# A change to a kernel

A Trainium2 kernel in Tile. Each change is traced through the code before it is run; then its result is given, and at the end why.

## The inputs

From the reference program:

~~~python
D_MODEL = 1024
BATCH = 1
SEQ = 2048
DEPTH = 1
N_MIXERS = 4
EXPAND = 2
EXP_WIDTH = EXPAND * D_MODEL
CHUNK = 128
GM_HEADS = 8
GM_HEAD_DIM = EXP_WIDTH // GM_HEADS
CONV_WIDTH = 31
SHORT_CONV_WIDTH = 3
POOL_WINDOWS = (2, 4, 8, 16)
POOL_GROUP = EXP_WIDTH // len(POOL_WINDOWS)
EPS = 1e-6
N_GM = (DEPTH + 3) // N_MIXERS
N_CV = (DEPTH + 2) // N_MIXERS
N_SC = (DEPTH + 1) // N_MIXERS
N_PL = DEPTH // N_MIXERS
kernel_name = "hybrid_interleaved_conv_pool_gmlp_encoder"
_first_inputs = setup_inputs
_narrow_inputs = setup_inputs
~~~

The reference program's inputs, by name, type and shape:

~~~text
x: float32 [1, 2048, 1024]
c: float32 [1, 1024]
norm_g: float32 [1, 1024]
ada_w: float32 [1, 1024, 3072]
ada_b: float32 [1, 3072]
gm_w_in: float32 [1, 1024, 6144]
gm_ln_g: float32 [1, 2048]
gm_ln_b: float32 [1, 2048]
gm_sp_w: float32 [1, 8, 128, 128]
gm_sp_b: float32 [1, 8, 128]
gm_w_out: float32 [1, 2048, 1024]
cv_w_in: float32 [0, 1024, 6144]
cv_dw_w: float32 [0, 31, 2048]
cv_dw_b: float32 [0, 2048]
cv_ln_g: float32 [0, 2048]
cv_ln_b: float32 [0, 2048]
cv_w_out: float32 [0, 2048, 1024]
sc_w_in: float32 [0, 1024, 8192]
sc_conv_w: float32 [0, 3, 2048]
sc_w_out: float32 [0, 2048, 1024]
pl_w_in: float32 [0, 1024, 4096]
pl_w: float32 [0, 4, 512, 512]
pl_b: float32 [0, 4, 512]
pl_scale: float32 [0, 2048]
pl_w_out: float32 [0, 2048, 1024]
final_g: float32 [1024]
~~~

## The kernel

This version passes the check below. Parts that the changes do not touch are left out, as marked.

~~~python
from contextlib import ExitStack
from functools import partial
import concourse.bass as bass
import concourse.tile as tile
from concourse import mybir
from concourse.masks import make_identity
from concourse._compat import with_exitstack
F32 = mybir.dt.float32
F32R = mybir.dt.float32r
BF16 = mybir.dt.bfloat16
AF = mybir.ActivationFunctionType
ALU = mybir.AluOpType
PSUM = bass.MemoryType.PSUM
DRAM = bass.MemoryType.DRAM
P = 128
EPS = 1e-6
@with_exitstack
def kernel_body(
    ctx: ExitStack,
    tc: tile.TileContext,
    x: bass.AP,
    c: bass.AP,
# ... lines 23 to 33 left out
):
    nc = tc.nc
    T, D = x.shape
    E = w_out.shape[0]
    H = sp_w.shape[0]
    NB = 2
    TB = T // NB
    HT = TB // 2
    NCH = TB // P
    KD = D // P
    KH = KD // 2
    KE = E // P
    FU = E // H
    FB = 512
    NDB = D // FB
    NF = 2
    NP = 5
    const = ctx.enter_context(tc.tile_pool(name="const", bufs=1))
    spool = ctx.enter_context(tc.tile_pool(name="spool", bufs=1))
    wraw = ctx.enter_context(tc.tile_pool(name="wraw", bufs=1))
    whp = ctx.enter_context(tc.tile_pool(name="whp", bufs=4))
    wlp = ctx.enter_context(tc.tile_pool(name="wlp", bufs=4))
    stat = ctx.enter_context(tc.tile_pool(name="stat", bufs=1, side="right"))
    small = ctx.enter_context(tc.tile_pool(name="small", bufs=2, side="right"))
    cp = ctx.enter_context(tc.tile_pool(name="cp", bufs=15, side="right"))
    acc = ctx.enter_context(tc.tile_pool(name="acc", bufs=6, space=PSUM))
    aux = ctx.enter_context(tc.tile_pool(name="aux", bufs=2, space=PSUM))
    dram = ctx.enter_context(tc.tile_pool(name="dram", bufs=1, space=DRAM))
    def acc_bank(name):
        return acc.tile([P, 512], F32, tag="acc", name=name)
    def aux_bank(name):
        return aux.tile([P, 512], F32, tag="aux", name=name)
    A11, A12, A22, S1, S2, S3, S4 = range(7)
    v_dram = [dram.tile([P, NCH, FB], F32, name=f"v_dram{j}") for j in range(H // 2)]
    g_dram = [
        [dram.tile([P, 2, NB, HT], F32, name=f"g_dram{i}_{j}") for j in range(H // 2)]
        for i in range(7)
    ]
    h_dram = dram.tile([P, KD, TB], F32, name="h_dram")
    hs_dram = {
        i: [dram.tile([P, HT], F32, name=f"hs_dram{i}_{k}") for k in range(KH)]
        for i in range(3, 7)
    }
    c1_dram = [dram.tile([P, HT], F32, name=f"c1_dram{i}") for i in range(4 + NP)]
    c11_dram = [dram.tile([P, HT], F32, name=f"c11_dram{j}") for j in range(NP)]
    gate_dram = dram.tile([1, D], F32, name="gate_dram")
    addt_dram = dram.tile([P, KE, P], F32, name="addt_dram")
    mhalf = const.tile([P, NCH], F32, name="mhalf")
    mscale = const.tile([P, KD], F32, name="mscale")
    mshift = const.tile([P, KD], F32, name="mshift")
    c_act = const.tile([P, KD], F32, name="c_act")
    lm = const.tile([P, NCH], F32, name="lm")
    lr = const.tile([P, NCH], F32, name="lr")
    mv = const.tile([P, NCH, 2], F32, name="mv")
    lncols = const.tile([P, 2 * KE], F32, name="lncols")
    R_LG, R_LB = 0, KE
    nc.vector.memset(mhalf, -0.5)
    ident = const.tile([P, P], F32, name="ident")
    make_identity(nc, ident)
    ones = const.tile([P, P], F32, name="ones")
    nc.vector.memset(ones, 1.0)
    rows = const.tile([P, P], F32, name="rows")
    spT = const.tile([P, H, P], F32, name="spT")
    n_stat = NCH * (H // 2) * 6
    stats = stat.tile([P, n_stat + 16], F32, name="stats")[:, :n_stat].rearrange(
        "p (n i s) -> p n i s", n=NCH, s=6
    )
    ones_r = stat.tile([P, P], F32R, name="ones_r")
    nc.scalar.activation(ones_r, ones, AF.Copy)
    cols = stat.tile([P, 4 * KD], F32, name="cols")
    ssq = stat.tile([P, 44, 2], F32, name="ssq")
# ... lines 105 to 110 left out
    def rstd_of(ss, n, name):
        r = small.tile([P, n], F32, tag="rstd", name=name)
        m = small.tile([P, n], F32, tag="rstd_in", name=name + "_m")
        nc.vector.tensor_scalar(m, ss, 1.0 / D, EPS, op0=ALU.mult, op1=ALU.add)
        nc.gpsimd.tensor_tensor(r, m, mhalf[:, :n], op=ALU.pow)
        return r
    def normalize_steps(xt, name):
        sq = c_tile(f"sq_{name}", (P, D), BF16)
        ss = small.tile([P, 1], F32, tag="ss", name=f"ss_{name}")
        nc.scalar.activation(sq, xt, AF.Square, accum_out=ss)
        r = rstd_of(ss, 1, f"r_{name}")
        yield
        nc.vector.tensor_scalar(xt, xt, r, None, op0=ALU.mult)
        yield
    def normalize_x(xt, name):
        for _ in normalize_steps(xt, name):
            pass
    def split(hi, lo, src):
        nc.scalar.activation(hi, src, AF.Copy)
        nc.vector.tensor_tensor(lo, src, hi.bitcast(F32), op=ALU.subtract)
    def split_w(src, name, shape=(P, KH, P)):
        hi = whp.tile(list(shape), F32R, tag="hi", name=f"hi_{name}")
        lo = wlp.tile(list(shape), F32R, tag="lo", name=f"lo_{name}")
        split(hi, lo, src)
        return hi, lo
    def mm3(ps, sh, sl, mh, ml, first, last):
        nc.tensor.matmul(ps, lhsT=sh, rhs=mh, start=first, stop=False)
        nc.tensor.matmul(ps, lhsT=sh, rhs=ml, start=False, stop=False)
        nc.tensor.matmul(ps, lhsT=sl, rhs=mh, start=False, stop=last)
    def c_tile(name, shape=(P, HT), dt=F32):
        return cp.tile(list(shape), dt, tag="c", name=name)
    S = [[None] * KH for _ in range(7)]
    def s_slot(i, k, part, dt, name, shape=(P, HT)):
        return spool.tile(list(shape), dt, tag=f"s{part}{i}_{k}", name=name)
    def put(b, i, k, src):
        hi = s_slot(i, k, "h", F32R, f"sh_{b}_{i}_{k}")
        lo = s_slot(i, k, "l", F32R, f"sl_{b}_{i}_{k}")
        split(hi, lo, src)
        S[i][k] = (hi, lo)
    def strassen_sums(a11, a12, a21, a22, t3, t1, t2, t4, store):
        for i, t, p, q, o in (
            (S3, t3, a11, a21, ALU.subtract), (S1, t1, a21, a22, ALU.add),
            (S2, t2, t1, a11, ALU.subtract), (S4, t4, a12, t2, ALU.subtract),
        ):
            nc.vector.tensor_tensor(t, p, q, op=o)
            store(i, t)
    R_C, R_G, R_SH, R_SC, NR = 0, KD, 2 * KD, 3 * KD, 4 * KD
    def mod_load(pool, j):
        if j % 3 == 2:
            aw = pool.tile([P, 2, KD, P], F32, tag="aw", name=f"aw_{j}")
        else:
            aw = wraw.tile([P, 2, KD, P], F32, tag=f"raw{j % 3}", name=f"aw_{j}")
        for s in range(2):
            nc.sync.dma_start(aw[:, s], ada_v[:, :, s * D + j * P:s * D + (j + 1) * P])
        return aw
    def mod_sum(j, aw):
        am = s_slot(A22, j % KH, "hl"[j // KH], F32, f"am_{j}", (P, 2, 2, P))
        for k in range(KD):
            a, ck = am[:, k % 2], c_act[:, k:k + 1]
            if k < 2 and j:
                nc.scalar.activation(a, aw[:, :, k, :], AF.Copy, scale=ck)
            elif k < 2:
                nc.vector.tensor_scalar(a, aw[:, :, k, :], ck, None, op0=ALU.mult)
            else:
                nc.vector.scalar_tensor_tensor(a, aw[:, :, k, :], ck, a, op0=ALU.mult, op1=ALU.add)
            if k in (3, 5, 6):
                yield None
        nc.vector.tensor_tensor(am[:, 0], am[:, 0], am[:, 1], op=ALU.add)
        pm = aux_bank(f"pm_{j}")
        for s in (1, 0):
            nc.tensor.matmul(
                pm[:, s:s + 1], lhsT=am[:, 0, s, :], rhs=ones[:, 0:1], start=True, stop=True
            )
        yield pm
    def mod_cols(cols, j, pm):
        nc.vector.tensor_tensor(
            mscale[:, j:j + 1], pm[:, 1:2], cols[:, R_SC + j:R_SC + j + 1], op=ALU.add
        )
        nc.vector.tensor_scalar(
            mscale[:, j:j + 1], mscale[:, j:j + 1], 1.0, cols[:, R_G + j:R_G + j + 1],
            op0=ALU.add, op1=ALU.mult,
        )
        nc.vector.tensor_tensor(
            mshift[:, j:j + 1], pm[:, 0:1], cols[:, R_SH + j:R_SH + j + 1], op=ALU.add
        )
    def modulate(out, src, k):
        nc.scalar.activation(
            out, src, AF.Identity, bias=mshift[:, k:k + 1], scale=mscale[:, k:k + 1]
        )
    def load_half(pool, m):
        tiles = []
        for ch in range(HT // P):
            xt = pool.tile([P, D], F32, tag="x", name=f"x_{m}_{ch}", bufs=4)
            t0 = m * HT + ch * P
            nc.sync.dma_start(xt, x[t0:t0 + P, :])
            tiles.append(xt)
        return tiles
    def transpose_half(tiles, m, k, bank):
        ps = bank(f"psx_{m}_{k}")
        for ch, xt in enumerate(tiles):
            nc.tensor.transpose(ps[:, ch * P:(ch + 1) * P], xt[:, k * P:(k + 1) * P], ident)
        return ps
    def first_load(k):
        r = slice(k * P, (k + 1) * P)
        i = S1 if k < KH else S2
        wv = s_slot(i, k % KH, "h", F32, f"wfv_{k}")
        nc.sync.dma_start(wv, w_in[r, E:E + FB])
        wu = s_slot(i, k % KH, "l", F32, f"wfu_{k}", (P, NF, P))
        nc.sync.dma_start(
            wu, w_in[r, 0:NF * FU].rearrange("p (j f) -> p j f", f=FU)[:, :, 0:P]
        )
        return wv, wu
    def first_split(k, raws):
        return split_w(raws[0], f"wfv_{k}", (P, FB)), split_w(raws[1], f"wfu_{k}", (P, NF, P))
    class Unit:
        def __init__(self, b, kind, j):
            self.b, self.kind, self.j = b, kind, j
            self.name = f"{b}_{kind}_{j}"
            self.c11 = self.c12 = self.u2 = self.raw = None
            self.saved = b == 0 and kind == "u" and j < NP
            self.func = AF.Silu if kind == "z" else AF.Gelu_apprx_tanh
        def load(self):
            tag = "raw0" if self.kind == "u" else "raw1"
            raw = wraw.tile([P, KD, FU], F32, tag=tag, name=f"raw_{self.name}")
            nc.sync.dma_start(raw, wq[self.kind][:, :, self.j * FU:(self.j + 1) * FU])
            self.raw = raw
            self.b11, self.b12 = raw[:, 0:KH, 0:P], raw[:, 0:KH, P:FU]
            self.b21, self.b22 = raw[:, KH:KD, 0:P], raw[:, KH:KD, P:FU]
        def prod(self, i, w, name):
            hi, lo = w
            ps = acc_bank(f"{name}_{self.name}")
            for k in range(KH):
                mm3(ps, hi[:, k, :], lo[:, k, :], *S[i][k], k == 0, k == KH - 1)
            return ps
        def tile(self, name):
            return c_tile(f"{name}_{self.name}")
        def finish(self, t):
            nc.scalar.activation(t, t, self.func)
        def add(self, ps, t, out=None):
            nc.vector.tensor_tensor(t if out is None else out, ps, t, op=ALU.add)
        def first(self, ps1, ps2):
            if ps2 is None:
                self.c1 = self.tile("c1")
                nc.scalar.activation(self.c1, ps1, AF.Copy)
                nc.sync.dma_start(c1_dram[4 + self.j], self.c1)
            else:
                t = self.tile("c11")
                self.add(ps2, self.c1, t)
                self.finish(t)
                nc.sync.dma_start(c11_dram[self.j], t)
        def ahead_load(self):
            c0 = self.j * FU
            self.ahead = []
            for r in range(2):
                t = c_tile(f"wa_{r}_{self.name}", (P, KH, P))
                nc.sync.dma_start(t, wq["u"][:, r * KH:(r + 1) * KH, c0:c0 + P])
                self.ahead.append(t)
        def weights(self, p, k=0):
            def sub(t, s):
                nc.vector.tensor_tensor(t, s, t, op=ALU.subtract)
            n = f"{p}_{self.name}"
            if self.saved and p in ("p1", "p2"):
                return split_w(self.ahead[p == "p2"], n)
            if p == "p1":
                return split_w(self.b11, n)
            sub(self.b11, self.b12 if p == "p5" else self.b22)
            w = split_w(self.b11, n)
            if p == "p6":
                sub(self.b11, self.b21)
                sub(self.b12, self.b22)
            return w
        def multiply(self, p, k, w):
            if self.saved and p == "p1":
                self.first(self.prod(A11, w, p), None)
            elif self.saved and p == "p2":
                self.first(None, self.prod(A12, w, p))
            elif p == "p1":
                self.p1(w)
            elif p == "p5":
                self.p5(w)
            else:
                self.p6(w)
        def p1(self, w=None):
            self.c1 = self.tile("c1")
            if self.saved:
                nc.sync.dma_start(self.c1, c1_dram[4 + self.j])
            else:
                ps = self.prod(A11, w or self.weights("p1"), "p1")
                nc.scalar.activation(self.c1, ps, AF.Copy)
        def p5(self, w=None):
            self.ps5 = self.prod(S1, w or self.weights("p5"), "p5")
        def p6(self, w=None):
            ps = self.prod(S2, w or self.weights("p6"), "p6")
            self.u2 = self.c1 if self.saved else self.tile("u2")
            self.u4 = self.tile("u4")
            self.add(ps, self.c1, self.u2)
            self.add(self.ps5, self.u2, self.u4)
        def p3(self):
            w = split_w(self.b22, f"b22_{self.name}")
            ps = self.prod(S4, w, "p3")
            self.c12 = self.tile("c12")
            self.add(ps, self.u4, self.c12)
            self.finish(self.c12)
        def p7(self):
            w = split_w(self.b12, f"t3_{self.name}")
            ps = self.prod(S3, w, "p7")
            self.c22 = self.tile("c22") if self.c12 is None else self.u4
            self.add(ps, self.u4, self.c22)
            self.finish(self.c22)
            self.add(ps, self.u2)
        def p4(self):
            w = split_w(self.b11, f"t4_{self.name}")
            ps = self.prod(A22, w, "p4")
            self.add(ps, self.u2)
            self.finish(self.u2)
        def p2(self):
            if self.saved:
                self.c11 = self.tile("c11")
                nc.sync.dma_start(self.c11, c11_dram[self.j])
                return
            w = split_w(self.b21, f"b21_{self.name}")
            ps = self.prod(A12, w, "p2")
            self.c11 = self.c1
            self.add(ps, self.c1)
            self.finish(self.c11)
        def parts(self):
            return {(0, 0): self.c11, (0, 1): self.c12, (1, 0): self.u2, (1, 1): self.c22}
    class Group:
        LEFT = {"p1": A11, "p2": A12, "p5": S1, "p6": S2, "p3": S4, "p7": S3, "p4": A22}
        def __init__(self, b, g):
            self.b, self.g = b, g
            self.name = f"{b}_v_{g}"
            self.q, self.c1, self.u4, self.left = {}, {}, {}, {}
            self.spilled = b == 0 and g == 1
        def load(self, r, f, slot):
            pool = wraw if slot[0] == "r" else vp
            t = pool.tile([P, KH, FB], F32, tag=slot, name=f"b{r}{f}_{self.name}", bufs=1)
            c0 = E + (2 * self.g + f) * FB
            nc.sync.dma_start(t, w_k[:, r * KH:(r + 1) * KH, c0:c0 + FB])
            self.q[r, f] = t
        def weights(self, p, k):
            def sub(t, s):
                nc.vector.tensor_tensor(t, s, t, op=ALU.subtract)
            b11, b12, b21, b22 = [
                self.q[rf][:, k] if rf in self.q else None
                for rf in ((0, 0), (0, 1), (1, 0), (1, 1))
            ]
            if p == "p5":
                sub(b11, b12)
            elif p == "p6":
                sub(b11, b22)
            elif p == "p3":
                sub(b12, b22)
            w = {"p2": b21, "p3": b22, "p7": b12}.get(p, b11)
            hl = split_w(w, f"{p}_{k}_{self.name}", (P, FB))
            if p == "p6":
                sub(b11, b21)
            return hl
# ... lines 369 to 382 left out
        def evict(self, p, ch, ps):
            def tile(name):
                return c_tile(f"{name}_{ch}_{self.name}", (P, FB))
            def add(t, s, o=None):
                nc.vector.tensor_tensor(t if o is None else o, t, s, op=ALU.add)
            if p == "p1":
                self.c1[ch] = tile("c1")
                nc.scalar.activation(self.c1[ch], ps, AF.Copy)
                if self.spilled:
                    nc.sync.dma_start(c1_dram[ch], self.c1[ch])
            elif p == "p2":
                t = tile("c11")
                add(self.c1[ch], ps, t)
                self.finish(0, 0, ch, t)
            elif p == "p5":
                self.u4[ch] = tile("u4")
                nc.scalar.activation(self.u4[ch], ps, AF.Copy)
            elif p == "p6":
                add(self.c1[ch], ps)
                add(self.u4[ch], self.c1[ch])
            elif p == "p3":
                t = tile("c12")
                add(self.u4[ch], ps, t)
                self.finish(0, 1, ch, t)
            elif p == "p7":
                add(self.u4[ch], ps)
                self.finish(1, 1, ch, self.u4[ch])
                add(self.c1[ch], ps)
            else:
                add(self.c1[ch], ps)
                self.finish(1, 0, ch, self.c1[ch])
        def finish(self, m, f, ch, t):
            i, n = 2 * self.g + f, m * (HT // P) + ch
            nc.scalar.activation(t, t, AF.Gelu_apprx_tanh)
            nc.vector.bn_stats(stats[:, n, i, :], t)
            nc.sync.dma_start(v_dram[i][:, n, :], t)
            self.left[n] = self.left.get(n, 2) - 1
            if self.g and not self.left[n]:
                nc.vector.bn_aggr(mv[:, n, :], stats[:, n])
    def project_v(seq, hook, right=()):
        steps = [
            (n, g, p, k)
            for n, (g, p) in enumerate(seq) for k in range(KH if isinstance(g, Group) else 1)
        ]
        right = list(right)
        for i, (n, g, p, k) in enumerate(steps):
            for _, g2, p2, k2 in steps[len(right):i + 4]:
                right.append(g2.weights(p2, k2))
            g.multiply(p, k, right[i])
            if i + 1 == len(steps) or steps[i + 1][0] > n:
                hook(n)
    def load_v(b, j, mv, lr):
        vt = vp.tile([P, NCH, FU], F32, tag=f"v{j % 2}", name=f"vn_{b}_{j}", bufs=1)
        nc.sync.dma_start(vt, v_dram[j // 2][:, :, j % 2 * FU:(j % 2 + 1) * FU])
        for ch in range(NCH):
            nc.scalar.activation(
                vt[:, ch, :], vt[:, ch, :], AF.Identity, bias=lm[:, ch:ch + 1],
                scale=lr[:, ch:ch + 1],
            )
        at = vp.tile([P, 2, P], F32, tag="at", name=f"at_{b}_{j}")
        nc.sync.dma_start(at, addt_dram[:, 2 * j:2 * j + 2, :])
        return vt, at
# ... lines 445 to 448 left out
        pm = (acc_bank if spare else aux_bank)(f"pmix_{n}")
# ... lines 450 to 465 left out
        def store(i, t):
            nc.sync.dma_start(g_dram[i][u.j // 2][:, u.j % 2, u.b], t)
# ... lines 468 to 475 left out
    def prepare_ln():
        lrows = c_tile("lrows", (P, P))
        nc.sync.dma_start(lrows[0:KE, :], ln_g.rearrange("o (k p) -> (o k) p", p=P))
        nc.sync.dma_start(lrows[KE:2 * KE, :], ln_b.rearrange("o (k p) -> (o k) p", p=P))
        yield
        ps = aux_bank("ps_lrows")
        nc.tensor.transpose(ps[:, :2 * KE], lrows[:2 * KE, :], ident[:2 * KE, :2 * KE])
        nc.vector.tensor_copy(lncols, ps[:, :2 * KE])
    def prepare_spatial(g):
# ... lines 485 to 492 left out
        ps = aux_bank(f"ps_sp_{g}")
# ... lines 494 to 499 left out
        ps = aux_bank(f"ps_rs_{g}")
        sum_rows(ps, spT[:, 4 * g:4 * g + 4, :].rearrange("p h q -> p (h q)"), f"rs_{g}")
        at = vp.tile([P, 4, 2, P], F32, tag="hx", name=f"addt_{g}", bufs=1)
# ... lines 503 to 513 left out
    def sum_rows(ps, src, name):
        hi, lo = c_tile(f"sh_{name}", dt=F32R), c_tile(f"sl_{name}", dt=F32R)
        split(hi, lo, src)
        for n, t in enumerate((hi, lo)):
            nc.tensor.matmul(ps, lhsT=ones_r, rhs=t, start=n == 0, stop=n == 1)
    def prepare_gate(n, gate_sum):
        k, db = divmod(n, NDB)
        sl = slice(db * FB, (db + 1) * FB)
        gw = c_tile(f"gw_{n}", (P, FB))
        nc.sync.dma_start(gw, ada_v[:, k, 2 * D + db * FB:2 * D + (db + 1) * FB])
        ck = c_act[:, k:k + 1]
        if k == 0:
            nc.vector.tensor_scalar(gate_sum[:, sl], gw, ck, None, op0=ALU.mult)
        else:
            nc.vector.scalar_tensor_tensor(
                gate_sum[:, sl], gw, ck, gate_sum[:, sl], op0=ALU.mult, op1=ALU.add
            )
    def finish_gate(gate_sum):
        for b in range(NDB):
            ps = aux_bank(f"ps_gate_{b}")
            sl = slice(b * FB, (b + 1) * FB)
            grow = c_tile(f"grow_{b}")
            nc.sync.dma_start(grow[0:1, :], ada_b[:, 2 * D + b * FB:2 * D + (b + 1) * FB])
            sum_rows(ps, gate_sum[:, sl], f"gate_{b}")
            nc.vector.tensor_tensor(grow[0:1, :], ps[0:1, :], grow[0:1, :], op=ALU.add)
            nc.sync.dma_start(gate_dram[:, sl], grow[0:1, :])
    def prepare_h(tp):
        xt = vp.tile([P, D], F32, tag="hx", name=f"x_1_{tp}", bufs=1)
        t0 = TB + tp * P
        nc.sync.dma_start(xt, x[t0:t0 + P, :])
        yield
        normalize_x(xt, f"1_{tp}")
        yield
        for i in range(KD // 4):
            ps = aux_bank(f"psh_{tp}_{i}")
            ht = c_tile(f"ht_{tp}_{i}", (P, 4, P))
            for kk in range(4):
                k = 4 * i + kk
                nc.tensor.transpose(ps[:, kk * P:(kk + 1) * P], xt[:, k * P:(k + 1) * P], ident)
            for kk in range(4):
                modulate(ht[:, kk, :], ps[:, kk * P:(kk + 1) * P], 4 * i + kk)
            nc.sync.dma_start(h_dram[:, 4 * i:4 * i + 4, tp * P:(tp + 1) * P], ht)
        yield
    def prepare_sums(k):
        t = []
        for r, kk in ((0, k), (0, k + KH), (1, k), (1, k + KH)):
            t.append(c_tile(f"hq_{kk}_{r}"))
            nc.sync.dma_start(t[-1], h_dram[:, kk, r * HT:(r + 1) * HT])
        t.append(c_tile(f"hq_{k}_s"))
        strassen_sums(
            *t[:4], t[4], t[2], t[0], t[1],
            lambda i, s: nc.sync.dma_start(hs_dram[i][k], s),
        )
    fresh = {}
    def refill(i):
        fresh[i] = []
        for k in range(KH):
            hi = s_slot(i, k, "h", F32R, f"sh_1_{i}_{k}")
            lo = s_slot(i, k, "l", F32R, f"sl_1_{i}_{k}")
            if i < S1:
                kk = k + (KH if i else 0)
                src = h_dram[:, kk, HT:] if i == A22 else h_dram[:, kk, :HT]
            else:
                src = hs_dram[i][k]
            raw = lo.bitcast(F32)
            nc.sync.dma_start(raw, src)
            fresh[i].append((hi, lo))
    def split_fresh(i):
        for k, (hi, lo) in enumerate(fresh.pop(i)):
            split(hi, lo, lo.bitcast(F32))
            S[i][k] = (hi, lo)
    def layer_norm():
        nc.vector.tensor_scalar(lm, mv[:, :, 1], EPS, None, op0=ALU.add)
        nc.gpsimd.tensor_tensor(lr, lm, mhalf, op=ALU.pow)
        nc.vector.tensor_scalar(lm, mv[:, :, 0], -1.0, None, op0=ALU.mult)
        nc.gpsimd.tensor_tensor(lm, lm, lr, op=ALU.mult)
    groups = [[Group(b, g) for g in range(2)] for b in range(NB)]
    units = [Unit(b, kind, j) for b in range(NB) for j in range(H) for kind in "uz"]
    NU = len(units) // NB
    with tc.tile_pool(name="start", bufs=1) as st:
        nc.sync.dma_start(rows[R_C:R_C + KD, :], c.rearrange("o (k p) -> (o k) p", p=P))
        nc.sync.dma_start(
            rows[R_G:R_G + KD, :], norm_g.rearrange("o (k p) -> (o k) p", p=P)
        )
        nc.sync.dma_start(
            rows[R_SH:R_SH + 2 * KD, :],
            ada_b[:, 0:2 * D].rearrange("o (k p) -> (o k) p", p=P),
        )
        ps_r = aux_bank("ps_rows")
        nc.tensor.transpose(ps_r[:, :NR], rows[:NR, :], ident[:NR, :NR])
        nc.scalar.activation(c_act, ps_r[:, R_C:R_C + KD], AF.Silu)
        nc.vector.tensor_copy(cols, ps_r[:, :NR])
        aws, wf, pm = {}, {}, {}
        for k in range(2):
            aws[k] = mod_load(st, k)
        xh = load_half(st, 0)
        for k in range(3):
            if k == 2:
                aws[k] = mod_load(st, k)
            wf[k] = first_load(k)
        a1, first = [], []
        firsts = [units[2 * j] for j in range(NF)]
        v0, v1 = groups[0]
        spun = acc_bank("spun")
        def spin(n):
            for _ in range(n):
                nc.tensor.matmul(spun[:, :P], lhsT=ident, rhs=ident, start=True, stop=True)
        def take_a1(k, ps=None):
            if ps is None:
                ps = transpose_half(xh, 0, k, aux_bank)
            t = s_slot(S4, k % KH, "hl"[k // KH], F32, f"a1_{k}")
            if k == 0:
                modulate(t, ps, k)
            elif k in (1, 3):
                nc.vector.tensor_copy(t, ps)
            else:
                nc.scalar.activation(t, ps, AF.Copy)
            a1.append(t)
        written = {mybir.EngineType.DVE, mybir.EngineType.Activation}
        with tc.manual_schedule(engines=written | {mybir.EngineType.PE}):
            spin(20)
            *_, pm[0] = mod_sum(0, aws[0])
            mod_cols(cols, 0, pm[0])
            sums = mod_sum(1, aws[1])
            psx = [acc_bank(f"psx_0_{k}") for k in range(5)]
            for ch, xt in enumerate(xh):
                spin((16, 3, 3, 0)[ch])
                norm = normalize_steps(xt, f"0_{ch}")
                next(norm)
                pm[1] = next(sums)
                next(norm)
                for k in range(5):
                    nc.tensor.transpose(
                        psx[k][:, ch * P:(ch + 1) * P], xt[:, k * P:(k + 1) * P], ident
                    )
            spin(6)
            ws = [first_split(k, wf[k]) for k in range(2)]
            for k in range(5):
                take_a1(k, psx[k])
                if k == 0:
                    put(0, A11, 0, a1[0])
        with tc.manual_schedule(engines=written):
            for k in range(KD):
                if k + 3 < KD:
                    aws[k + 3] = mod_load(st, k + 3)
                    wf[k + 3] = first_load(k + 3)
                if k == 4:
                    x2 = load_half(st, 1)
                    v1.load(0, 0, "raw0")
                    v1.load(1, 0, "raw1")
                if k + 2 < KD:
                    sums = mod_sum(k + 2, aws[k + 2])
                    if k < 4:
                        next(sums)
                if k:
                    modulate(a1[k], a1[k], k)
                i = A11 if k < KH else A12
                if k:
                    put(0, i, k % KH, a1[k])
                if k + 1 < KD:
                    mod_cols(cols, k + 1, pm[k + 1])
                if 0 < k < KH:
                    take_a1(KH + k)
                if k + 2 < KD:
                    *_, pm[k + 2] = sums
                if k == KH:
                    for ch in range(4):
                        v0.evict("p1", ch, first[ch])
                    for j in range(NF):
                        firsts[j].first(first[4 + j], None)
                if k % KH == 0:
                    first = [acc_bank(f"p{k // KH + 1}_{j}") for j in range(4 + NF)]
                sh, sl = S[i][k % KH]
                edges = k % KH == 0, k % KH == KH - 1
                for ch in range(4):
                    cs = slice(ch * P, (ch + 1) * P)
                    mm3(first[ch], sh[:, cs], sl[:, cs], *ws[k][0], *edges)
                for j in range(NF):
                    hi, lo = ws[k][1]
                    mm3(first[4 + j], hi[:, j], lo[:, j], sh, sl, *edges)
                if 0 < k < KD - 1:
                    ws.append(first_split(k + 1, wf[k + 1]))
        right = [v1.weights("p1", k) for k in range(2)]
        for ch in range(4):
            v0.evict("p2", ch, first[ch])
        units[4].ahead_load()
        for ch, xt in enumerate(x2):
            normalize_x(xt, f"0_{4 + ch}")
        for j in range(NF):
            firsts[j].first(None, first[4 + j])
        a21, a22 = [], []
        for k in range(KH):
            for kk, a, hl in ((k, a21, "h"), (k + KH, a22, "l")):
                ps = transpose_half(x2, 1, kk, aux_bank)
                a.append(s_slot(S3, k, hl, F32, f"a2_{kk}"))
                modulate(a[k], ps, kk)
            put(0, A22, k, a22[k])
    gp = ctx.enter_context(tc.tile_pool(name="gate", bufs=1))
    scope = ExitStack()
    vp = scope.enter_context(tc.tile_pool(name="vp", bufs=2))
    gate_sum = gp.tile([P, D], F32, tag="gate", name="gate_sum")
    heads, gate = {}, []
    def sums_0(n):
        sub = ALU.subtract
        for k in range(KH):
            a11, a12 = a1[k], a1[k + KH]
            if n == 0:
                nc.vector.tensor_tensor(a22[k], a21[k], a22[k], op=ALU.add)
                put(0, S1, k, a22[k])
            elif n == 1:
                nc.vector.tensor_tensor(a22[k], a22[k], a11, op=sub)
                put(0, S2, k, a22[k])
            elif n == 2:
                t = c_tile(f"st_{S4}_{k}")
                nc.vector.tensor_tensor(t, a12, a22[k], op=sub)
                nc.vector.tensor_tensor(a11, a11, a21[k], op=sub)
                put(0, S3, k, a11)
                put(0, S4, k, t)
    def preparations():
        ln = prepare_ln()
        next(ln)
        sp = [prepare_spatial(g) for g in range(2)]
        next(sp[0])
        yield
        next(ln, None)
        next(sp[0])
        next(sp[1])
        yield
        next(sp[0], None)
        next(sp[1])
        yield
        next(sp[1], None)
        hs = [prepare_h(tp) for tp in range(NCH)]
        next(hs[0])
# ... lines 748 to 780 left out
    def side(i):
        next(prep, None)
        if i in (6, 8, 10, 12):
            prepare_sums((6, 8, 10, 12).index(i))
        if 0 <= i - NU < KD:
            for db in range(NDB):
                prepare_gate(NDB * (i - NU) + db, gate_sum)
        elif i - NU == KD:
            finish_gate(gate_sum)
# ... lines 790 to 822 left out
    def project(i, u, rest):
        turn = i == NU - 1
        def change(i):
            if turn:
                refill(i)
        if i == len(units) - 1:
            gate.append(gp.tile([P, D], F32, tag="gate", name="gate"))
# ... lines 830 to 874 left out
    def mixed_hook(n):
        if mixed[n] in seq_0:
            hook_0(seq_0.index(mixed[n]))
        elif mixed[n] == (units[4], "p2"):
            sums_0(1)
# ... lines 880 to 895 left out
    op = ctx.enter_context(tc.tile_pool(name="out", bufs=1))
    fg = op.tile([P, D], F32, name="fg")
    nc.sync.dma_start(fg, final_g.rearrange("(o d) -> o d", o=1).broadcast_to([P, D]))
    rows = [(b, ch) for b in range(NB) for ch in range(HT // P)]
    halves = [slice(db * FB, (db + 1) * FB) for db in range(NDB)]
    order = [A11, S1, S2, S3, A22, S4, A12]
    NS = len(order) * H
    NT = 4
    def q_slot(i, n, name, dt=F32):
        return s_slot(i, n // 2, "hl"[n % 2], dt, name)
    def w_load(i, r, f, k):
        t = q_slot(i, k, f"w_{r}{f}_{k}")
        r0 = k * FU + r * P
        nc.sync.dma_start(t, w_out[r0:r0 + P, halves[f]])
        return t
    def w_gate(t, f):
        nc.vector.tensor_tensor(t, t, gate[0][:, halves[f]], op=ALU.mult)
    def g_load(n):
        t = wraw.tile([P, 2, NB, HT], F32, tag=f"raw{n // 2 % 2}", name=f"gr_{n}")
        nc.sync.dma_start(t, g_dram[order[n // H]][n % H // 2])
        return t
    b11 = [w_load(A11, 0, 0, k) for k in range(2)]
    raws = {0: g_load(0)}
    b11 += [w_load(A11, 0, 0, k) for k in range(2, H)]
    b12, b22, b21 = [], [], []
    def weights(n):
        p, k = divmod(n, H)
        sub = ALU.subtract
        if p == 0:
            w = b11[k]
            w_gate(w, 0)
        elif p == 1:
            w = b11[k]
            w_gate(b12[k], 1)
            nc.vector.tensor_tensor(w, b12[k], w, op=sub)
        elif p == 2:
            w = b11[k]
            w_gate(b22[k], 1)
            nc.vector.tensor_tensor(w, b22[k], w, op=sub)
        elif p == 3:
            w = b12[k]
            nc.vector.tensor_tensor(w, b22[k], w, op=sub)
        elif p == 4:
            w = b11[k]
            w_gate(b21[k], 0)
            nc.vector.tensor_tensor(w, b21[k], w, op=sub)
        else:
            w = b22[k] if p == 5 else b21[k]
        return split_w(w, f"o_{n}", (P, FB))
    def prepare(n):
        h = n - (NS - NT)
        if h < 0:
            raw = raws[n // 2][:, n % 2]
            gh = op.tile([P, NB, HT], F32R, tag="gh", name=f"gh_{n}", bufs=2)
            gl = op.tile([P, NB, HT], F32R, tag="gl", name=f"gl_{n}", bufs=2)
# ... lines 951 to 957 left out
    def hold(h):
        k = H - NT + h
        hls = []
        for b in range(NB):
            hi, lo = [
                q_slot((A11, S2)[h // 2], h % 2 * 4 + 2 * b + i, f"held_{h}_{b}_{i}", F32R)
                for i in range(2)
            ]
            nc.sync.dma_start(lo.bitcast(F32), g_dram[order[-1]][k // 2][:, k % 2, b])
            hls.append((hi, lo))
        return hls
    def out_mm(n, ps, b, ch, first, last, hs=slice(0, FB)):
        left, (hi, lo) = preps[n]
        cs = slice(ch * P, (ch + 1) * P)
        mm3(
            ps[:, hs], left[b][0][:, cs], left[b][1][:, cs], hi[:, hs], lo[:, hs],
            first, last,
        )
    def x_load(b, ch, m, f):
        t = c_tile(f"x_{b}_{ch}_{m}{f}")
        t0 = b * TB + m * HT + ch * P
        nc.sync.dma_start(t, x[t0:t0 + P, halves[f]])
        return t
    def to_out(t, b, ch, m, f):
        t0 = b * TB + m * HT + ch * P
        nc.sync.dma_start(out[t0:t0 + P, halves[f]], t)
    def plus(t, s):
        nc.vector.tensor_tensor(t, t, s, op=ALU.add)
    def square(t, m, b, ch, f):
        sq = c_tile(f"sq_{b}_{ch}_{m}{f}", (P, FB), BF16)
        nc.scalar.activation(sq, t, AF.Square, accum_out=ssq[:, 2 * (b * 4 + ch) + f, m:m + 1])
    def scale(ts, m, b, ch):
        n = f"{b}_{ch}_{m}"
        i = 2 * (b * 4 + ch)
        st = small.tile([P, 1], F32, tag="ss", name=f"sty_{n}")
        nc.vector.tensor_tensor(st, ssq[:, i, m:m + 1], ssq[:, i + 1, m:m + 1], op=ALU.add)
        r = rstd_of(st, 1, f"ry_{n}")
        for f, t in enumerate(ts):
            nc.vector.scalar_tensor_tensor(
                t, t, r, fg[:, halves[f]], op0=ALU.mult, op1=ALU.mult
            )
            to_out(t, b, ch, m, f)
    c1, u2, u4, c22 = {}, {}, {}, {}
    late = {}
    def take(i, bk, name, ps):
        t = q_slot(i, rows.index(bk), f"{name}_{bk[0]}_{bk[1]}")
        nc.scalar.activation(t, ps, AF.Copy)
        return t
    def add_bank(bk, acc_t, ps):
        if rows.index(bk) % 2 == 0:
            plus(acc_t, ps)
        else:
            late[bk] = c_tile(f"late_{bk[0]}_{bk[1]}")
            nc.scalar.activation(late[bk], ps, AF.Copy)
    def add_late(bk, acc_t):
        if bk in late:
            plus(acc_t, late.pop(bk))
    def evict(p, bk):
        ps = po[bk]
        if p == 0:
            c1[bk] = take(S3, bk, "c1", ps)
        elif p == 1:
            u4[bk] = take(A12, bk, "u4", ps)
        elif p == 2:
            u2[bk] = q_slot(A22, rows.index(bk), f"u2_{bk[0]}_{bk[1]}")
            if rows.index(bk) % 2 == 0:
                nc.vector.tensor_tensor(u2[bk], c1[bk], ps, op=ALU.add)
            else:
                nc.scalar.activation(u2[bk], ps, AF.Copy)
        elif p == 3:
            c22[bk] = take(S1, bk, "c22", ps)
        elif p == 4:
            add_bank(bk, u2[bk], ps)
        else:
            add_bank(bk, u4[bk], ps)
    def x_wanted(p):
        return {3: [(1, 0)], 4: [(1, 1), (0, 0)], 5: [(0, 1)]}.get(p, [])
# ... lines 1035 to 1059 left out
    preps, po, held = {}, {}, {}
    preps[0] = prepare(0)
    units[-1].p2()
    for _ in rest:
# ... lines 1064 to 1095 left out
    def rstd_mean(i, s, pre):
        m = small.tile([P, 1], F32, tag="rstd_in", name=f"my_{i}")
        nc.vector.tensor_scalar(m, s, 1.0 / D, pre, op0=ALU.mult, op1=ALU.add)
        r = small.tile([P, 1], F32, tag="rstd", name=f"ry_{i}")
        nc.gpsimd.tensor_tensor(r, m, mhalf[:, :1], op=ALU.pow)
        return r
    def times_fg(bk, hs):
        nc.vector.tensor_tensor(cf[bk][:, hs], c1[bk][:, hs], fg[:, hs], op=ALU.mult)
    def close(bk, r):
        nc.vector.tensor_scalar(cf[bk], cf[bk], r, None, op0=ALU.mult)
        to_out(cf[bk], *bk, 0, 0)
        t = u4[bk]
        nc.scalar.activation(t, t, AF.Copy, scale=r)
        to_out(t, *bk, 0, 1)
    def close_last(bk, r):
        b, ch = bk
        t0 = b * TB + ch * P
        t, cut = u4[bk], slice(0, FB // 2)
        rest = slice(FB // 2, FB)
        nc.vector.tensor_scalar(cf[bk], cf[bk], r, None, op0=ALU.mult)
        nc.scalar.activation(t[:, cut], t[:, cut], AF.Copy, scale=r)
        to_out(cf[bk], *bk, 0, 0)
        nc.vector.tensor_scalar(t[:, rest], t[:, rest], r, None, op0=ALU.mult)
        to_out(t, *bk, 0, 1)
    closing, cf = None, {}
    with tc.manual_schedule(engines={mybir.EngineType.DVE}):
# ... lines 1122 to 1148 left out
_INS = [
# ... lines 1150 to 1152 left out
def kernel(**inputs):
# ... lines 1154 to 1160 left out
    for name in _INS:
# ... lines 1162 to 1166 left out
        args.append(
            nc.dram_tensor(
# ... lines 1169 to 1171 left out
    shape = arrays["in_x_dram"].shape
    args.append(
        nc.dram_tensor("out_dram", shape, _mybir.dt.float32, kind="ExternalOutput").ap()
# ... lines 1175 to 1180 left out
~~~

## The check

Each version is built for the chip and then run in the instruction-level simulator with its race detector on. The run must end, and the outputs must be finite and agree with the reference within bounds. A version can fail by a data race, a semaphore race, a deadlock, NaN or inf, wrong values, a read of memory that it has not written, or a refusal by the build. The simulator fills memory that was never written with NaN and refuses most reads of bytes that still belong to an earlier tile. Tile gives a tile its slot at its first write; tiles of one tag take their slots in the order in which the code first writes them, while other ready work may be reordered; a deadlock over slots is found when the kernel is built. The race detector takes semaphore waits and drains, with what follows from them, as order. Queue order serves between TensorE's matmuls and transposes, except in the row-tile case below; on another engine it does not order a compute instruction's write after an earlier compute instruction's read, whatever the distance. It also counts as data races, when nothing orders them, two engines on one PSUM bank and 32-partition quadrant, reads included; two matmuls from different row tiles of one tiling mode into one bank and quadrant; and two Pool instructions in which different Q7 cores both read or both write the same 16 partitions, the cores being counted from each operand's start partition. A wait on an engine's compute instruction covers its earlier compute instructions. Most reads of SBUF or PSUM bytes last written under another tensor's name are refused, padding included.

## Change 1, to the kernel above

~~~diff
--- before.py
+++ after.py
@@ -163,35 +163,33 @@
         for s in range(2):
             nc.sync.dma_start(aw[:, s], ada_v[:, :, s * D + j * P:s * D + (j + 1) * P])
         return aw
-    def mod_sum(j, aw):
-        am = s_slot(A22, j % KH, "hl"[j // KH], F32, f"am_{j}", (P, 2, 2, P))
-        for k in range(KD):
-            a, ck = am[:, k % 2], c_act[:, k:k + 1]
-            if k < 2 and j:
-                nc.scalar.activation(a, aw[:, :, k, :], AF.Copy, scale=ck)
-            elif k < 2:
-                nc.vector.tensor_scalar(a, aw[:, :, k, :], ck, None, op0=ALU.mult)
-            else:
-                nc.vector.scalar_tensor_tensor(a, aw[:, :, k, :], ck, a, op0=ALU.mult, op1=ALU.add)
-            if k in (3, 5, 6):
-                yield None
-        nc.vector.tensor_tensor(am[:, 0], am[:, 0], am[:, 1], op=ALU.add)
+    def mod_tile(j):
+        return s_slot(A22, j % KH, "hl"[j // KH], F32, f"am_{j}", (P, 2, P))
+    def mod_begin(j, aw, am):
+        ck = c_act[:, 0:1]
+        if j == 1:
+            nc.vector.tensor_scalar(am, aw[:, :, 0, :], ck, None, op0=ALU.mult)
+        else:
+            nc.scalar.activation(am, aw[:, :, 0, :], AF.Copy, scale=ck)
+    def mod_add(aw, am, ks):
+        for k in ks:
+            nc.vector.scalar_tensor_tensor(
+                am, aw[:, :, k, :], c_act[:, k:k + 1], am, op0=ALU.mult, op1=ALU.add
+            )
+    def mod_column(j, am):
         pm = aux_bank(f"pm_{j}")
         for s in (1, 0):
             nc.tensor.matmul(
-                pm[:, s:s + 1], lhsT=am[:, 0, s, :], rhs=ones[:, 0:1], start=True, stop=True
+                pm[:, s:s + 1], lhsT=am[:, s, :], rhs=ones[:, 0:1], start=True, stop=True
             )
-        yield pm
+        return pm
     def mod_cols(cols, j, pm):
-        nc.vector.tensor_tensor(
-            mscale[:, j:j + 1], pm[:, 1:2], cols[:, R_SC + j:R_SC + j + 1], op=ALU.add
+        nc.vector.tensor_scalar(
+            mscale[:, j:j + 1], pm[:, 1:2], cols[:, R_SC + j:R_SC + j + 1],
+            cols[:, R_G + j:R_G + j + 1], op0=ALU.add, op1=ALU.mult,
         )
-        nc.vector.tensor_scalar(
-            mscale[:, j:j + 1], mscale[:, j:j + 1], 1.0, cols[:, R_G + j:R_G + j + 1],
-            op0=ALU.add, op1=ALU.mult,
-        )
-        nc.vector.tensor_tensor(
-            mshift[:, j:j + 1], pm[:, 0:1], cols[:, R_SH + j:R_SH + j + 1], op=ALU.add
+        nc.scalar.activation(
+            mshift[:, j:j + 1], pm[:, 0:1], AF.Identity, bias=cols[:, R_SH + j:R_SH + j + 1]
         )
     def modulate(out, src, k):
         nc.scalar.activation(
@@ -220,8 +218,16 @@
             wu, w_in[r, 0:NF * FU].rearrange("p (j f) -> p j f", f=FU)[:, :, 0:P]
         )
         return wv, wu
-    def first_split(k, raws):
-        return split_w(raws[0], f"wfv_{k}", (P, FB)), split_w(raws[1], f"wfu_{k}", (P, NF, P))
+    def first_upper(k, raws):
+        ws = []
+        for raw, shape, name in zip(raws, ((P, FB), (P, NF, P)), ("wfv", "wfu")):
+            hi = whp.tile(list(shape), F32R, tag="hi", name=f"hi_{name}_{k}")
+            lo = wlp.tile(list(shape), F32R, tag="lo", name=f"lo_{name}_{k}")
+            nc.scalar.activation(hi, raw, AF.Copy)
+            ws.append((hi, lo))
+        return ws
+    def first_lower(w, raw):
+        nc.vector.tensor_tensor(w[1], raw, w[0].bitcast(F32), op=ALU.subtract)
     class Unit:
         def __init__(self, b, kind, j):
             self.b, self.kind, self.j = b, kind, j
@@ -591,68 +597,111 @@
     units = [Unit(b, kind, j) for b in range(NB) for j in range(H) for kind in "uz"]
     NU = len(units) // NB
     with tc.tile_pool(name="start", bufs=1) as st:
+        aws, wf, pm, am = {}, {}, {}, {}
+        aws[0] = mod_load(st, 0)
         nc.sync.dma_start(rows[R_C:R_C + KD, :], c.rearrange("o (k p) -> (o k) p", p=P))
-        nc.sync.dma_start(
-            rows[R_G:R_G + KD, :], norm_g.rearrange("o (k p) -> (o k) p", p=P)
-        )
         nc.sync.dma_start(
             rows[R_SH:R_SH + 2 * KD, :],
             ada_b[:, 0:2 * D].rearrange("o (k p) -> (o k) p", p=P),
         )
-        ps_r = aux_bank("ps_rows")
-        nc.tensor.transpose(ps_r[:, :NR], rows[:NR, :], ident[:NR, :NR])
-        nc.scalar.activation(c_act, ps_r[:, R_C:R_C + KD], AF.Silu)
-        nc.vector.tensor_copy(cols, ps_r[:, :NR])
-        aws, wf, pm = {}, {}, {}
-        for k in range(2):
+        nc.sync.dma_start(
+            rows[R_G:R_G + KD, :], norm_g.rearrange("o (k p) -> (o k) p", p=P)
+        )
+        xh = load_half(st, 0)
+        wf[0] = first_load(0)
+        for k in (1, 2):
             aws[k] = mod_load(st, k)
-        xh = load_half(st, 0)
-        for k in range(3):
-            if k == 2:
-                aws[k] = mod_load(st, k)
             wf[k] = first_load(k)
-        a1, first = [], []
+        a1, first, ws = [], [], {}
         firsts = [units[2 * j] for j in range(NF)]
         v0, v1 = groups[0]
         spun = acc_bank("spun")
         def spin(n):
             for _ in range(n):
                 nc.tensor.matmul(spun[:, :P], lhsT=ident, rhs=ident, start=True, stop=True)
-        def take_a1(k, ps=None):
-            if ps is None:
-                ps = transpose_half(xh, 0, k, aux_bank)
-            t = s_slot(S4, k % KH, "hl"[k // KH], F32, f"a1_{k}")
-            if k == 0:
-                modulate(t, ps, k)
-            elif k in (1, 3):
-                nc.vector.tensor_copy(t, ps)
+        def a1_tile(k):
+            a1.append(s_slot(S4, k % KH, "hl"[k // KH], F32, f"a1_{k}"))
+            return a1[k]
+        def upper(k):
+            if k:
+                modulate(a1[k], a1[k], k)
             else:
-                nc.scalar.activation(t, ps, AF.Copy)
-            a1.append(t)
-        written = {mybir.EngineType.DVE, mybir.EngineType.Activation}
-        with tc.manual_schedule(engines=written | {mybir.EngineType.PE}):
-            spin(20)
-            *_, pm[0] = mod_sum(0, aws[0])
+                modulate(a1_tile(0), psx[0], 0)
+            i, kk = (A11 if k < KH else A12), k % KH
+            hi, lo = [s_slot(i, kk, p, F32R, f"s{p}_0_{i}_{kk}") for p in "hl"]
+            S[i][kk] = (hi, lo)
+            nc.scalar.activation(hi, a1[k], AF.Copy)
+        def lower(k):
+            hi, lo = S[A11 if k < KH else A12][k % KH]
+            nc.vector.tensor_tensor(lo, a1[k], hi.bitcast(F32), op=ALU.subtract)
+        def products(k):
+            sh, sl = S[A11 if k < KH else A12][k % KH]
+            edges = k % KH == 0, k % KH == KH - 1
+            mm = []
+            for ch in range(4):
+                cs = slice(ch * P, (ch + 1) * P)
+                hi, lo = ws[k][0]
+                mm += [(first[ch], sh[:, cs], hi), (first[ch], sh[:, cs], lo),
+                       (first[ch], sl[:, cs], hi)]
+            for j in range(NF):
+                hi, lo = ws[k][1]
+                ps = first[4 + j]
+                mm += [(ps, hi[:, j], sh), (ps, hi[:, j], sl), (ps, lo[:, j], sh)]
+            for n, (ps, left, right) in enumerate(mm):
+                nc.tensor.matmul(
+                    ps, lhsT=left, rhs=right, start=edges[0] and n % 3 == 0,
+                    stop=edges[1] and n % 3 == 2,
+                )
+                yield
+        def some(steps, n):
+            for _ in range(n):
+                next(steps, None)
+        engines = {
+            mybir.EngineType.DVE, mybir.EngineType.Activation, mybir.EngineType.PE
+        }
+        with tc.manual_schedule(engines=engines):
+            spin(6)
+            ps_r = aux_bank("ps_rows")
+            nc.tensor.transpose(ps_r[:, :NR], rows[:NR, :], ident[:NR, :NR])
+            nc.scalar.activation(c_act, ps_r[:, R_C:R_C + KD], AF.Silu)
+            nc.vector.tensor_copy(cols, ps_r[:, :NR])
+            nc.vector.tensor_scalar(
+                cols[:, R_SC:R_SC + KD], cols[:, R_SC:R_SC + KD], 1.0, None, op0=ALU.add
+            )
+            spin(13)
+            norm = [normalize_steps(xt, f"0_{ch}") for ch, xt in enumerate(xh)]
+            am[0] = mod_tile(0)
+            mod_begin(0, aws[0], am[0])
+            mod_add(aws[0], am[0], range(1, 5))
+            next(norm[0])
+            mod_add(aws[0], am[0], range(5, KD))
+            next(norm[0])
+            pm[0] = mod_column(0, am[0])
             mod_cols(cols, 0, pm[0])
-            sums = mod_sum(1, aws[1])
+            next(norm[1])
+            next(norm[1])
+            next(norm[2])
+            next(norm[2])
+            ws[0] = first_upper(0, wf[0])
+            first_lower(ws[0][0], wf[0][0])
+            next(norm[3])
+            first_lower(ws[0][1], wf[0][1])
+            next(norm[3])
             psx = [acc_bank(f"psx_0_{k}") for k in range(5)]
             for ch, xt in enumerate(xh):
-                spin((16, 3, 3, 0)[ch])
-                norm = normalize_steps(xt, f"0_{ch}")
-                next(norm)
-                pm[1] = next(sums)
-                next(norm)
+                spin((3, 5, 4, 3)[ch])
                 for k in range(5):
                     nc.tensor.transpose(
                         psx[k][:, ch * P:(ch + 1) * P], xt[:, k * P:(k + 1) * P], ident
                     )
             spin(6)
-            ws = [first_split(k, wf[k]) for k in range(2)]
-            for k in range(5):
-                take_a1(k, psx[k])
-                if k == 0:
-                    put(0, A11, 0, a1[0])
-        with tc.manual_schedule(engines=written):
+            upper(0)
+            am[1] = mod_tile(1)
+            mod_begin(1, aws[1], am[1])
+            mod_add(aws[1], am[1], range(1, 2))
+            lower(0)
+            for k in range(1, 5):
+                nc.scalar.activation(a1_tile(k), psx[k], AF.Copy)
             for k in range(KD):
                 if k + 3 < KD:
                     aws[k + 3] = mod_load(st, k + 3)
@@ -661,38 +710,40 @@
                     x2 = load_half(st, 1)
                     v1.load(0, 0, "raw0")
                     v1.load(1, 0, "raw1")
+                if k % KH == 0:
+                    first = [acc_bank(f"p{k // KH + 1}_{j}") for j in range(4 + NF)]
+                mm = products(k)
+                some(mm, 8 if k else 13)
+                if k + 1 < KD:
+                    mod_add(aws[k + 1], am[k + 1], range(4 if k else 2, KD))
+                    ws[k + 1] = first_upper(k + 1, wf[k + 1])
+                    first_lower(ws[k + 1][0], wf[k + 1][0])
+                    pm[k + 1] = mod_column(k + 1, am[k + 1])
                 if k + 2 < KD:
-                    sums = mod_sum(k + 2, aws[k + 2])
-                    if k < 4:
-                        next(sums)
-                if k:
-                    modulate(a1[k], a1[k], k)
-                i = A11 if k < KH else A12
-                if k:
-                    put(0, i, k % KH, a1[k])
+                    am[k + 2] = mod_tile(k + 2)
+                    mod_begin(k + 2, aws[k + 2], am[k + 2])
+                if 0 < k < KH:
+                    ps = transpose_half(xh, 0, KH + k, aux_bank)
+                for _ in mm:
+                    pass
                 if k + 1 < KD:
                     mod_cols(cols, k + 1, pm[k + 1])
+                    first_lower(ws[k + 1][1], wf[k + 1][1])
+                    if k == 0:
+                        spin(5)
+                if k + 2 < KD:
+                    mod_add(aws[k + 2], am[k + 2], range(1, 4))
+                if k + 1 < KD:
+                    upper(k + 1)
                 if 0 < k < KH:
-                    take_a1(KH + k)
-                if k + 2 < KD:
-                    *_, pm[k + 2] = sums
-                if k == KH:
+                    nc.scalar.activation(a1_tile(KH + k), ps, AF.Copy)
+                if k + 1 == KH:
                     for ch in range(4):
                         v0.evict("p1", ch, first[ch])
                     for j in range(NF):
                         firsts[j].first(first[4 + j], None)
-                if k % KH == 0:
-                    first = [acc_bank(f"p{k // KH + 1}_{j}") for j in range(4 + NF)]
-                sh, sl = S[i][k % KH]
-                edges = k % KH == 0, k % KH == KH - 1
-                for ch in range(4):
-                    cs = slice(ch * P, (ch + 1) * P)
-                    mm3(first[ch], sh[:, cs], sl[:, cs], *ws[k][0], *edges)
-                for j in range(NF):
-                    hi, lo = ws[k][1]
-                    mm3(first[4 + j], hi[:, j], lo[:, j], sh, sl, *edges)
-                if 0 < k < KD - 1:
-                    ws.append(first_split(k + 1, wf[k + 1]))
+                if k + 1 < KD:
+                    lower(k + 1)
         right = [v1.weights("p1", k) for k in range(2)]
         for ch in range(4):
             v0.evict("p2", ch, first[ch])
~~~

### Trace

1. The diff, hunk by hunk.
   - `mod_sum` becomes `mod_tile`/`mod_begin`/`mod_add`/`mod_column`. One accumulator of (P,2,P) on the A22 slot tags; `pm_j` in an `aux` bank.
   - `mod_cols`: one two-scalar DVE op for `mscale`, one ACT op for `mshift`. `cols` R_SC is raised by 1 beforehand.
   - `first_split` becomes `first_upper` (ACT, tag `hi`) and `first_lower` (DVE, tag `lo`).
   - Start block: DMA order changes; `take_a1` becomes `a1_tile`/`upper`/`lower`; `products` is a generator of 18 matmuls. One `manual_schedule` now covers DVE, ACT and PE, loop included.
   - Loop body: products are interleaved with the column matmul and the transposes. `spin(5)` appears at k == 0, and the p1 evictions move to k == 3.

2. `mod_tile` holds 2×128 fp32 = 1 KiB per partition, while the tag also serves `put(0, A22, ...)` tiles of 512 fp32 = 2 KiB, so there is no growth. Is every product added once? For j=1: `mod_begin` takes k=0, then `range(1, 2)`, then at loop k=0 `range(2, KD)`: 0, 1, 2..7. For j=2: begin at k=0 and `range(1, 4)`, then at k=1 `range(4, KD)`. For j=7: begin at k=5, finish at k=6. Each sum is complete before `mod_column(k + 1, ...)`.

3. `mod_cols`: (pm1 + (sc + 1))·g equals the old ((pm1 + sc) + 1)·g. The `+1` over `cols[:, R_SC:R_SC + KD]` is issued after the `tensor_copy` of `cols`, and Tile adds the wait. Both [P,1] scalars are fp32, which the Trainium skill's DVE scalar page requires to match. The ACT op reads PSUM with an SBUF bias, which is legal. `cols` was also written by `tensor_copy(cols, ps_r[:, :NR])` before use, under its own name.

4. `hi`/`lo` have 4 slots each and every `ws[k]` takes two. `ws[0]` and `ws[1]` fill them. At k=1 `first_upper(2, ...)` needs the slots of `ws[0]`, whose last readers are the products of trip 0, earlier on PE. At k=6 `ws[7]` needs `ws[5]`, finished in trip 5. `lo` first writes come in the order wfv, wfu, as the tiles are named. No cycle here.

5. `aux`, 2 slots: `ps_rows`, `pm_0`; at k=0 `pm_1` needs one slot, and `ps_rows` is already read by `c_act` and `cols`. At k=1 `pm_2` and `psx_0_5` need the two slots; `pm_0` was read by `mod_cols(cols, 0, pm[0])` and `pm_1` by `mod_cols` at the end of trip 0. At k=3 `pm_4` and `psx_0_7` replace `pm_3` and `psx_0_6`, both read in trip 2. The slots turn over.

6. `acc` has `bufs=6`, all under tag `acc`. First writes in order:
   - `spun`, by `spin(6)`: one slot taken;
   - `psx_0_0` to `psx_0_4`, by the transposes: five more, so all six are taken;
   - `p1_0` to `p1_5`, by `products(0)`: six more.
   
   The psx banks are read by `upper(0)` and by `nc.scalar.activation(a1_tile(k), psx[k], AF.Copy)` for 1..4, all written before the loop, so five slots come free without help from PE. The sixth p1 bank can only come from `spun`.

7. Question: when is `spun` released? A release depends on all accessors of the tile. In the old code the last one was `spin(6)` after the transposes, ahead of any p1 matmul. In the new code there is one more: `if k == 0: spin(5)`, after `mod_cols(cols, k + 1, pm[k + 1])`. It writes `spun[:, :P]`, the same handle; nothing reassigns `spun` in the printed lines.

8. Trip k=0 on PE, in written order. `some(mm, 13)` yields 12 matmuls on `first[0]` to `first[3]` and one on `first[4]`. Then `mod_column(1, ...)`, two matmuls. Then `for _ in mm: pass` runs the remaining five: two on `first[4]`, three on `first[5]`. Only after those comes `spin(5)`. So `p1_5`, or `p1_0` if slots are handed out in rotation, must be first written before `spin(5)` and needs the slot that `spun` holds until `spin(5)` is done.

9. Can the scheduler move `spin(5)` forward to break this? The loop is indented inside `with tc.manual_schedule(engines=engines)`, and `engines` includes `mybir.EngineType.PE`, so PE keeps the written order. Could another tile give a sixth slot? Seven tiles would have to be live: `spun` plus six p1 banks. The p1 banks accumulate until k=3 (`edges[1]`) and are evicted at `k + 1 == KH`, far later. Six slots do not hold seven. The wait has no end on any schedule, and it is a deadlock over slots, found when the kernel is built.

10. Remaining places. `wraw` raw0/raw1: `mod_load(3)` waits for the readers of `aws[0]`, issued before the loop; `mod_load(4)` at k=1 waits for `aws[1]`, read in trip 0. `x2` takes the x slots after the k=3 transposes of `xh`. The moved evictions at k=3 follow the products with `stop`, and the p2 banks at k=4 wait for them. Product terms for the units are hi·sh, hi·sl, lo·sh: the same set as before. None of these adds a fault. Whether left-out lines use `written` is not shown.

11. Weighing: the values, the `aux` banks and the weight slots work out. The fault in steps 6 to 9 is certain: seven live tiles in six `acc` banks under a fixed PE order, with the freeing write behind the blocked one. It is met at build, ahead of any simulated access, so the forecast is a deadlock.

Verdict before the run: it deadlocks (chance of passing: 5 in 100).

### Result

The version deadlocked.

~~~text
DeadlockException: Deadlock detected!
Tile p1_5_366 (needed by I-400, InstMatmult from kernel.py::651) is waiting for a slot of tag 'acc' of pool 'acc' (bufs=6); all of that tag's slots are held by p1_0_361, p1_1_362, p1_2_363, p1_3_364, p1_4_365, spun_210.
Tile hi_wfu_2_441 (needed by I-443, InstActivation from kernel.py::226) is waiting for a slot of tag 'hi' of pool 'whp' (bufs=4); all of that tag's slots are held by hi_wfu_0_278, hi_wfu_1_389, hi_wfv_1_386, hi_wfv_2_438.
Tile aw_6_537 (needed by I-538, InstDMACopy from kernel.py::164) is waiting for a slot of tag 'raw0' of pool 'wraw' (bufs=1); all of that tag's slots are held by aw_3_354.
Tile aw_7_610 (needed by I-611, InstDMACopy from kernel.py::164) is waiting for a slot of tag 'raw1' of pool 'wraw' (bufs=1); all of that tag's slots are held by aw_4_419.
Tile x_1_0_617 (needed by I-618, InstDMACopy from kernel.py::203) is waiting for a slot of tag 'x' of pool 'start' (bufs=4); all of that tag's slots are held by x_0_0_184, x_0_1_186, x_0_2_188, x_0_3_190.
If the tiles on a line above must be live at the same time, raise bufs= for their tag or give some of them another tag.
  line 1227, in kernel: with _tile.TileContext(nc) as tc:
~~~

## Trying a fix

Steps 6 to 9 found this fault. `p1_5_366` lacks a slot of the six in `acc`: `p1_0_361` to `p1_4_365` hold five, and `spun_210` is kept by the `spin(5)` behind `p1_5`. The repair gives those five matmuls an `aux` bank, keeping their place.

~~~diff
--- before.py
+++ after.py
@@ -731,4 +731,5 @@
                     first_lower(ws[k + 1][1], wf[k + 1][1])
                     if k == 0:
+                        spun = aux_bank("spun_1")
                         spin(5)
                 if k + 2 < KD:
~~~

`spin` looks up `spun` when called, so the `acc` tile ends with `spin(6)` and frees the sixth slot. In `aux`, `spun_1` follows `pm_1` and takes the slot of `pm_0`, already read by `mod_cols`; `pm_2` and `psx_0_5` then follow `pm_1` and `spun_1`. No space is added. The other four waits look like consequences of the first. The remaining risk is a race or another slot fault hidden in the rewritten loop. Chance of passing: 88 in 100.

The patched version passed the check.

The run confirms that the build finishes and the check passes, though the patched version was not run on a chip. The patch cures the fault: the late spin has its own bank and stays in its place, so no part of the change is given up. It occupies one more turn of `aux`. The pass shows that those turns work out, but not that `spun_1` takes the slot of `pm_0` rather than that of `ps_rows`. No other place needs mending.

## Why change 1 failed

The rule that decides the case is Tile's: a tile keeps its slot until its last accessor is done, and tiles of one tag are first written in code order. If the last access to a tile must come after the first write of a later tile that can only have its slot, neither ever runs; here the fixed PE order puts `spin(5)` behind `p1_5`. The earlier kernel was protected because its last write to `spun`, the `spin(6)` after the transposes, came before any p1 matmul.

On a chip. The build stops while the instructions are being ordered, so no program exists and nothing reaches a chip.

The trace in hindsight. The forecast was right. Step 8 decided it, with steps 6, 7 and 9, and these hold.

Step 8's open alternative, "or `p1_0` if slots are handed out in rotation", is settled: the message names `p1_5`. Step 4's weight slots are held up only downstream of the stuck products. Step 10 left `written` open; the pass of the patched version, which keeps that name removed, shows that it stops no build.

To carry over. When a change adds a late read or write of an old tile, and a fixed engine order or a dependency keeps it behind first writes of other tiles of its tag, count the old tile and those of the others that cannot be released before that access, against `bufs`.
